# A change to a kernel

A Trainium2 kernel in Tile. Each change is traced through the code before it is run; then its result is given, and at the end why.

## The inputs

From the reference program:

~~~python
D_MODEL = 1024
BATCH = 1
SEQ = 512
DEPTH = 2
CHUNK = 64
N_META = 16
N_HEADS_A = 8
HEAD_DIM = 64
D_A = N_HEADS_A * HEAD_DIM
N_IDX_HEADS = 8
IDX_DIM = HEAD_DIM
TOPK_MAX = 256
POOL_WINDOWS = (2, 4, 8, 16)
N_POOL_GROUPS = len(POOL_WINDOWS)
D_B = D_MODEL // 2
POOL_GROUP_DIM = D_B // N_POOL_GROUPS
Q_BLOCK = 128
ROPE_THETA = 10000.0
EPS = 1e-6
NEG_INF = -1e30
IN_WIDTHS = (D_A, HEAD_DIM, HEAD_DIM, D_A, D_B, D_B, N_IDX_HEADS * IDX_DIM, IDX_DIM, N_IDX_HEADS, 2 * D_MODEL)
D_IN = sum(IN_WIDTHS)
kernel_name = 'hybrid_dsa_pool_gated_block'
_drawn_inputs = setup_inputs
def setup_inputs(seed: int = 0) -> dict:
    key = jax.random.key(seed)
    ks = jax.random.split(key, 12)
    def nrm(k, shape, scale):
        return scale * jax.random.normal(k, shape, jnp.float32)
    return {
        'x': nrm(ks[0], (BATCH, SEQ, D_MODEL), 1.0),
        'meta_tokens': nrm(ks[1], (N_META, D_MODEL), 1.0),
        'norm_gain': 1.0 + nrm(ks[2], (DEPTH, D_MODEL), 0.05),
        'w_in': nrm(ks[3], (DEPTH, D_MODEL, D_IN), D_MODEL ** -0.5),
        'q_norm_gain': 1.0 + nrm(ks[4], (DEPTH, HEAD_DIM), 0.05),
        'k_norm_gain': 1.0 + nrm(ks[5], (DEPTH, HEAD_DIM), 0.05),
        'pool_w': nrm(ks[6], (DEPTH, N_POOL_GROUPS, POOL_GROUP_DIM, POOL_GROUP_DIM), POOL_GROUP_DIM ** -0.5),
        'pool_b': nrm(ks[7], (DEPTH, D_B), 0.02),
        'pool_scale': 1.0 + nrm(ks[8], (DEPTH, D_B), 0.1),
        'w_branch_a': nrm(ks[9], (DEPTH, D_A, D_MODEL), D_A ** -0.5),
        'w_branch_b': nrm(ks[10], (DEPTH, D_B, D_MODEL), D_B ** -0.5),
        'w_out': nrm(ks[11], (DEPTH, D_MODEL, D_MODEL), D_MODEL ** -0.5),
    }
def setup_inputs(seed=0):
    import zlib
    import numpy as np
    out = dict(_drawn_inputs(seed))
    spreads = {}
    factors = {'q_norm_gain': 8.0, 'k_norm_gain': 8.0, 'pool_b': 6.016}
    for name, (base, spread) in spreads.items():
        noise = np.random.default_rng([zlib.crc32(name.encode()), seed]).standard_normal(out[name].shape)
        drawn = base * np.exp(spread * noise) if base else spread * noise
        out[name] = jnp.asarray(drawn.astype(out[name].dtype))
    for name, factor in factors.items():
        out[name] = (out[name] * factor).astype(out[name].dtype)
    return out
~~~

## The kernel

This version passes the check below. Parts that the changes do not touch are left out, as marked.

~~~python
from collections import deque
from contextlib import ExitStack
import concourse.bass as bass
import concourse.tile as tile
from concourse import mybir
from concourse._compat import with_exitstack
F32 = mybir.dt.float32
F32R = mybir.dt.float32r
# ... lines 9 to 15 stand in the diff
NM = 16
NH = 8
HD = 64
EPS = 1e-6
BIG = 1e30
TAKEN = -3e38
# ... lines 22 to 51 stand in the diff
        chunks += [[(w_rows(w_a[l], c, 512), 0)] for c in (0, 512)]
        chunks += [[(w_rows(w_out[l], c, 256), 0)] for c in (0, 256, 512, 768)]
    W = {"load": 0, "prep": 0, "use": 0}
# ... lines 55 to 69 left out
    def w_prep_enqueue():
# ... lines 71 to 79 left out
        def step(s):
            r = raws[c][s]
            a, b = s * kt // 2, (s + 1) * kt // 2
            act.copy(hi[:, a:b], r)
            dve.tensor_sub(lo[:, a:b], r, f(hi[:, a:b]))
            if s == 1:
                del raws[c]
# ... lines 87 to 95 stand in the diff
        w_prep_enqueue()
        return w
    pend = deque()
    fill = deque()
    count = [0]
    rate = [1]
    def later(fn, n=2):
        pend.append((count[0] + n, fn))
    def pump(n=1):
        for _ in range(n):
            while fill:
                try:
                    next(fill[0])
# ... lines 109 to 116 stand in the diff
        for p in due:
# ... lines 118 to 169 stand in the diff
        gk = tmp.tile([128, 64], F32, tag="gk", name="gk", bufs=1)
        gp.tensor_scalar(gk, gains[:, 1, l], -0.125, None, op0=OP.mult)
        gq = gains[:, 0, l]
        def bc(g):
            return g[:, None, :].to_broadcast([128, 5, 64])
# ... lines 175 to 186 stand in the diff
    HT = {}
    def norm_half(l, hf, rstd):
        a, n = (0, HB) if hf == 0 else (HB, T - HB)
        rb = bank("a")
        for t in ((0, 1, 2) if hf == 0 else (3, 4)):
            s, m = TOK[t]
            pe.transpose(rb[:, s - a:s - a + m], rstd[:m, t:t + 1].to_broadcast([m, 128]), ident[:m, :m])
        hi = one.tile([128, KT, n], F32R, tag=f"h{hf}hi", name=f"h{hf}hi")
        lo = one.tile([128, KT, n], F32R, tag=f"h{hf}lo", name=f"h{hf}lo")
        HT[hf] = (hi, lo)
        for k in range(KT):
            t = tmp.tile([128, HB], F32, tag="tt", name="t", bufs=6)
            dve.scalar_tensor_tensor(t[:, :n], res[:, k, a:a + n], parT[:, l * 8 + k:l * 8 + k + 1], rb[:, :n],
                                     op0=OP.mult, op1=OP.mult)
            act.copy(hi[:, k], t[:, :n])
            (gp if k % 2 else dve).tensor_sub(lo[:, k], t[:, :n], f(hi[:, k]))
    def tok_group(t, w):
        s, m = TOK[t]
        hf = 0 if t <= 2 else 1
        o = s - hf * HB
        hi, lo = HT[hf]
        ps = bank("d")
        for k in range(KT):
            for j, (h, ww) in enumerate(((hi, w[0]), (hi, w[1]), (lo, w[0]))):
                pe.matmul(ps[:m, :256], h[:, k, o:o + m], ww[:, k, :], start=k == 0 and j == 0,
                          stop=k == KT - 1 and j == 2)
        return ps
    def dense(w, mt_, hf, o, n, rhs, kt=KT):
        ps = bank("d")
        hi, lo = rhs
        wh, wl = w
        for k in range(kt):
            lh, ll = wh[:, k, mt_ * 128:(mt_ + 1) * 128], wl[:, k, mt_ * 128:(mt_ + 1) * 128]
            for j, (a, b) in enumerate(((lh, hi), (lh, lo), (ll, hi))):
                pe.matmul(ps[:, :n], a, b[:, k, o:o + n], start=k == 0 and j == 0, stop=k == kt - 1 and j == 2)
        return ps
    def swapped(ap, h):
        return ap.rearrange("p (h a d) -> p h a d", h=h, a=2)[:, :, ::-1, :]
    def kv_post(l, t, ps):
        s, m = TOK[t]
        p2 = ps[:m, :256].rearrange("p (g c) -> p g c", g=2)[:, :, 0:64]
        sq = tmp.tile([128, 64], F32, tag="tt", name="sq", bufs=6)
        ss = small(1, "ss")
        act.activation(sq[:m], ps[:m, 0:64], AF.Square, accum_out=ss[:m])
        rk = small(1, "rk")
        inv_rms(rk[:m], ss[:m], HD)
# ... lines 233 to 261 stand in the diff
        t1 = tmp.tile([128, HB], F32, tag="tt", name="t1", bufs=6)
        t2 = tmp.tile([128, HB], F32, tag="tt", name="t2", bufs=6)
        v1 = t1[:m, :256].rearrange("p (h d) -> p h d", h=4)
        if normed:
            sq = tmp.tile([128, HB], F32, tag="tt", name="sq", bufs=6)
            act.activation(sq[:m, :256], ps[:m, :256], AF.Square)
            ss = small(4, "ss4")
            dve.tensor_reduce(ss[:m], sq[:m, :256].rearrange("p (h d) -> p h d", h=4), axis=AX.X, op=OP.add)
            rq = small(4, "rq")
# ... lines 271 to 277 stand in the diff
        gp.tensor_tensor(t1[:m, :256], t1[:m, :256], t2[:m, :256], op=OP.add)
        if normed:
            dve.tensor_tensor(v1, v1, rq[:m, :, None].to_broadcast([m, 4, 64]), op=OP.mult)
        qs = tmp.tile([128, 4, 128], F32R, tag="P", name="qs", bufs=3)
# ... lines 282 to 302 stand in the diff
                SC[i] = tmp.tile([128, n], F32, tag=f"sc{i}", name=f"sc{i}", bufs=1)
                dve.tensor_scalar(SC[i], r[:, :n], wsg[:, i, 0:1], 0.0, op0=OP.mult, op1=OP.add)
            else:
                dve.scalar_tensor_tensor(SC[i], r[:, :n], wsg[:, i, h:h + 1], SC[i], op0=OP.mult, op1=OP.add)
            yield
        if g == 1:
            dve.memset(SC[i][0:64, n - 64:n], -BIG)
    def topk_steps(tiles):
        for rnd in range(16):
# ... lines 312 to 321 stand in the diff
            dve.tensor_scalar(SC[i], SC[i], TAKEN, BIG, op0=OP.not_equal, op1=OP.mult)
            if i == 0:
                dve.memset(SC[0][0:64, n - 64:n], BIG)
# ... lines 325 to 416 stand in the diff
            tp = bank("d" if k % 2 else "a")
            for t in ts_:
                s, m = TOK[t]
# ... lines 420 to 454 stand in the diff
                    dst = qm[:, 4 * g:4 * g + 4, :]
                else:
# ... lines 457 to 468 stand in the diff
            for mi in range(2):
                j = 2 * c + mi
                for hf, a, n, o in halves:
                    ps = dense(w, mi, hf, o, n, HT[hf])
                    th = tmp.tile([128, HB], F32, tag="tt", name="th", bufs=6)
# ... lines 474 to 479 stand in the diff
        mlo = one.tile([128, 4, T], F32R, tag="Alo", name="mlo")
        def mix(j, u, pj, l=l, pw=pw, sb=sb, mhi=mhi, mlo=mlo, halves=halves):
            for hf, a, n, o in halves:
                ps = bank("a")
                pe.matmul(ps[:, :n], pw[:, j, :], pj[:, 16 + a:16 + a + n], start=True, stop=True)
                b = parT[:, 16 + 4 * l + j:17 + 4 * l + j]
                s = psc[:, 4 * l + j:4 * l + j + 1]
                d = sb[:, j, a:a + n]
                dve.scalar_tensor_tensor(d, ps[:, :n], b, d, op0=OP.add, op1=OP.mult)
# ... lines 489 to 499 stand in the diff
                    act.copy(u[:, 16 + a:16 + a + n], ps[:, :n])
                    group_done()
                cur, spare = u, None
# ... lines 503 to 509 stand in the diff
                wnd = float(2 << j)
# ... lines 511 to 517 stand in the diff
            for mi in range(2):
                j = j0 + mi
                if dst is None:
                    ta[j] = tmp.tile([128, T], F32, tag="B", name="ta", bufs=9)
                for hf, a, n, o in halves:
                    ps = dense(w, mi, hf, o, n, HT[hf])
# ... lines 524 to 548 stand in the diff
            w = chunk()
            for mi in range(4):
                j = 4 * c + mi
                for hf, a, n, o in halves:
                    ps = dense(w, mi, hf, a, n, (mhi, mlo), kt=4)
                    d = zb[:, j, a:a + n]
# ... lines 555 to 569 stand in the diff
            Z[hf] = (one.tile([128, KT, nn], F32R, tag=f"h{hf}hi", name=f"z{hf}hi"),
                     one.tile([128, KT, nn], F32R, tag=f"h{hf}lo", name=f"z{hf}lo"))
        for c in range(2):
            w = chunk()
            for mi in range(4):
                j = 4 * c + mi
                for hf, a, n, o in halves:
                    ps = dense(w, mi, hf, a, n, (ahi, alo), kt=4)
                    d = ta[j][:, a:a + n]
                    dve.scalar_tensor_tensor(d, d, 1.0, ps[:, :n], op0=OP.add, op1=OP.mult)
                    dve.tensor_add(d, d, zb[:, j, a:a + n])
                    act.copy(Z[hf][0][:, j, o:o + n], d)
# ... lines 582 to 608 stand in the diff
                    pe.matmul(sp[:m, t:t + 1], sq[:, s:s + m], ones, start=True, stop=True)
# ... lines 610 to 616 stand in the diff
                for t in range(1, 5):
                    s, m = TOK[t]
                    hf = 0 if t <= 2 else 1
                    o = s - hf * HB
                    tp = bank("a")
                    for b in range(2):
                        pe.transpose(tp[:, b * 128:(b + 1) * 128], res[:, 2 * c + b, s:s + 128], ident)
                    rt = tmp.tile([128, HB], F32, tag="tt", name="rt", bufs=6)
                    act.copy(rt[:, :256], tp[:, :256])
                    hi, lo = Z[hf]
                    ps = bank("d")
                    for k in range(KT):
                        for jj, (h, ww) in enumerate(((hi, w[0]), (hi, w[1]), (lo, w[0]))):
                            pe.matmul(ps[:, :256], h[:, k, o:o + m], ww[:, k, :], start=k == 0 and jj == 0,
                                      stop=k == KT - 1 and jj == 2)
                    ot = tmp.tile([128, HB], F32, tag="tt", name="ot", bufs=6)
# ... lines 633 to 640 stand in the diff
    0x3dcccccd, 0x3d99940d, 0x3d6655c2, 0x3d2cba15, 0x3d0186e3, 0x3cc2434f, 0x3c91ad39, 0x3c5a7bf2,
    0x3c23d70a, 0x3bf5b9b0, 0x3bb8449c, 0x3b8a2e77, 0x3b4f3e38, 0x3b1b690d, 0x3ae91528, 0x3aaec98e,
    0x3a83126f, 0x3a44948c, 0x3a136a16, 0x39dd1725, 0x39a5cb60, 0x3978a815, 0x393a7753, 0x390bd472]
def _tables():
    import numpy as np
    inv = np.array(_INV_FREQ, np.uint32).view(np.float32)
    ang = (np.arange(T, dtype=np.float32)[:, None] * inv[None, :]).astype(np.float64)
# ... lines 648 to 661 stand in the diff
    import concourse.bacc as bacc
# ... lines 663 to 669 stand in the diff
    args.append(nc.dram_tensor("out_0_dram", _OUT, F32, kind="ExternalOutput").ap())
    with tile.TileContext(nc) as tc:
        tile_block(tc, *args)
    r = run_bass_kernel_spmd(nc, [arrays], core_ids=[0])
    return r.results[0]["out_0_dram"]
~~~

## The check

Each version is built for the chip and then run in the instruction-level simulator with its race detector on. The run must end, and the outputs must be finite and agree with the reference within bounds. A version can fail by a data race, a semaphore race, a deadlock, NaN or inf, wrong values, a read of memory that it has not written, or a refusal by the build. The simulator fills memory that was never written with NaN and refuses most reads of bytes that still belong to an earlier tile. Tile gives a tile its slot at its first write; tiles of one tag take their slots in the order in which the code first writes them, while other ready work may be reordered; a deadlock over slots is found when the kernel is built. The race detector takes semaphore waits and drains, with what follows from them, as order. Queue order serves between TensorE's matmuls and transposes, except in the row-tile case below; on another engine it does not order a compute instruction's write after an earlier compute instruction's read, whatever the distance. It also counts as data races, when nothing orders them, two engines on one PSUM bank and 32-partition quadrant, reads included; two matmuls from different row tiles of one tiling mode into one bank and quadrant; and two Pool instructions in which different Q7 cores both read or both write the same 16 partitions, the cores being counted from each operand's start partition. A wait on an engine's compute instruction covers its earlier compute instructions. Most reads of SBUF or PSUM bytes last written under another tensor's name are refused, padding included.

## Change 1, to the kernel above

~~~diff
--- before.py
+++ after.py
@@ -9,7 +9,8 @@
 AF = mybir.ActivationFunctionType
 OP = mybir.AluOpType
 AX = mybir.AxisListType
-MANUAL = True
+def mark(label):
+    pass
 D = 1024
 KT = D // 128
 T = 528
@@ -22,30 +23,35 @@
 IDX_SCALE = (NH ** -0.5) * (HD ** -0.5)
 TOK = [(0, 16), (16, 128), (144, 128), (272, 128), (400, 128)]
 HB = 272
+NCOL = 968
+LB = 6
+LAG = 1
+R_TOPK = 1.25
+S_TOPK = 1
+R_ATT = 1.05
 NK = [144, 272, 400, 528]
 KPARTS = [[(0, 272)], [(0, 272)], [(0, 400)], [(0, 272), (272, 256)]]
 @with_exitstack
-def tile_block(ctx: ExitStack, tc: tile.TileContext, x, meta, norm_g, w_in, qn_g, kn_g, pool_w, pool_b, pool_s,
-               w_a, w_b, w_out, c_tab, out):
+def tile_block(ctx: ExitStack, tc: tile.TileContext, x, meta, w_in, pool_w, w_a, w_b, w_out, rows, hgain, c_tab, out):
     nc = tc.nc
     pe, act, dve, gp = nc.tensor, nc.scalar, nc.vector, nc.gpsimd
     one = ctx.enter_context(tc.tile_pool(name="one", bufs=1))
     wpool = ctx.enter_context(tc.tile_pool(name="wpool", bufs=2))
     tmp = ctx.enter_context(tc.tile_pool(name="tmp", bufs=2))
     psum = ctx.enter_context(tc.tile_pool(name="psum", bufs=4, space=bass.MemoryType.PSUM))
-    if MANUAL:
-        ctx.enter_context(tc.manual_schedule())
+    ctx.enter_context(tc.manual_schedule(engines={mybir.EngineType.PE}))
     def f(ap):
         return ap.bitcast(F32)
-    def bank(tag):
-        return psum.tile([128, 512], F32, tag=tag, name=tag)
+    BANKS = {"d": 3, "a": 4, "v": 1}
+    def bank(tag, dt=F32):
+        return psum.tile([128, 512], dt, tag=tag, name=tag, bufs=BANKS[tag])
     def w_rows(w, c0, cols):
         return w.rearrange("(k p) e -> p k e", p=128)[:, :, c0:c0 + cols]
     chunks = []
     for l in range(2):
         wi = w_rows(w_in[l], 0, w_in.shape[2])
         chunks.append([(wi[:, :, 512:640], 0), (wi[:, :, 2688:2816], 128)])
-        order = [2176, 2432, 0, 256, 1664, 1920, 1152, 1408, 3784, 640, 896, 4040, 4296, 4552]
+        order = [2176, 2432, 1664, 1920, 1408, 1152, 0, 640, 896, 256, 3784, 4040, 4296, 4552]
         chunks += [[(wi[:, :, c:c + 256], 0)] for c in order]
         chunks += [[(w_rows(w_b[l], c, 512), 0)] for c in (0, 512)]
         chunks += [[(wi[:, :, c:c + 256], 0)] for c in (2760, 3016, 3272, 3528)]
@@ -87,9 +93,11 @@
                 w_load()
         prep_q.append(lambda: step(0))
         prep_q.append(lambda: step(1))
-    def chunk():
+    def flush_prep():
         while prep_q:
             prep_q.popleft()()
+    def chunk():
+        flush_prep()
         c = W["use"]
         W["use"] += 1
         w = ready.pop(c)
@@ -109,8 +117,17 @@
                     break
                 except StopIteration:
                     fill.popleft()
+    credit = [0.0]
+    anchors = deque()
+    def last_dve():
+        for ins in reversed(nc.cur_bb.bb.instructions):
+            if ins.engine == mybir.EngineType.DVE:
+                return ins
     def group_done():
         count[0] += 1
+        anchors.append(last_dve())
+        if len(anchors) > LAG + 1:
+            anchors.popleft()
         if prep_q:
             prep_q.popleft()()
         due = [p for p in pend if p[0] <= count[0]]
@@ -118,52 +135,61 @@
             pend.remove(p)
         for p in due:
             p[1]()
-        pump(rate[0])
+        credit[0] += rate[0]
+        n = int(credit[0])
+        credit[0] -= n
+        pump(n)
     def flush():
         while pend:
             pend.popleft()[1]()
     def drain():
         while fill:
             pump()
-    consts = one.tile([128, 832], F32, name="consts")
+    warm = one.tile([128, 1], F32, name="warm")
+    ones = one.tile([128, 1], F32, name="ones")
+    dve.memset(ones, 1.0)
+    act.activation(warm, ones, AF.Exp)
+    consts = one.tile([128, NCOL], F32, name="consts")
     par = one.tile([32, 128], F32, name="par")
     gains = one.tile([128, 2, 2, 64], F32, name="gains")
     xt = one.tile([128, 4, D], F32, tag="C", name="xt")
     mt = one.tile([16, D], F32, tag="Alo", name="mt")
-    nc.scalar.dma_start(mt, meta)
-    for t in range(2):
-        nc.scalar.dma_start(xt[:, t, :], x[0, t * 128:(t + 1) * 128, :])
-    nc.sync.dma_start(consts[:, :128], c_tab[:, :128])
+    dma = nc.sync.dma_start
+    dma(consts[:, :328], c_tab[:, :328])
+    dma(mt, meta)
+    dma(xt[:, 0, :], x[0, 0:128, :])
+    dma(par, rows)
+    dma(xt[:, 1, :], x[0, 128:256, :])
     w_load()
     for t in range(2, 4):
-        nc.scalar.dma_start(xt[:, t, :], x[0, t * 128:(t + 1) * 128, :])
-    gp.dma_start(par[0:16], norm_g.rearrange("l (k p) -> (l k) p", p=128))
-    gp.dma_start(par[16:24], pool_b.rearrange("l (k p) -> (l k) p", p=128))
-    gp.dma_start(par[24:32], pool_s.rearrange("l (k p) -> (l k) p", p=128))
-    gp.dma_start(consts[:, 128:], c_tab[:, 128:])
-    gp.dma_start(gains[:, 0], bass.AP(tensor=qn_g.tensor, offset=qn_g.offset, ap=[[0, 128], [64, 2], [1, 64]]))
-    gp.dma_start(gains[:, 1], bass.AP(tensor=kn_g.tensor, offset=kn_g.offset, ap=[[0, 128], [64, 2], [1, 64]]))
+        dma(xt[:, t, :], x[0, t * 128:(t + 1) * 128, :])
+    dma(consts[:, 328:], c_tab[:, 328:])
+    dma(gains, bass.AP(tensor=hgain.tensor, offset=hgain.offset, ap=[[0, 128], [128, 2], [64, 2], [1, 64]]))
     w_load()
     ident = consts[:, 0:128]
-    ctab = consts[:, 128:448].rearrange("p (t d) -> p t d", t=5)
-    stab = consts[:, 448:768].rearrange("p (t d) -> p t d", t=5)
-    rect = consts[:, 768:832].rearrange("p (g c) -> p g c", g=4)
-    ones = one.tile([128, 1], F32, name="ones")
-    dve.memset(ones, 1.0)
+    rect = consts[:, 128:192].rearrange("p (g c) -> p g c", g=4)
+    repl = consts[:16, 192:320]
+    hmask = consts[:, 320:328]
+    ctab = consts[:, 328:648].rearrange("p (t d) -> p t d", t=5)
+    stab = consts[:, 648:968].rearrange("p (t d) -> p t d", t=5)
+    identr = one.tile([128, 128], F32R, name="identr")
+    act.copy(identr, ident)
     mhalf = one.tile([128, 1], F32, name="mhalf")
     dve.memset(mhalf, -0.5)
     parT = one.tile([128, 32], F32, name="parT")
     psc = one.tile([128, 8], F32, name="psc")
     res = one.tile([128, KT, T], F32, name="res")
-    KK = one.tile([128, 4, T], F32R, name="KK")
+    KK = one.tile([128, 2, T], F32R, name="KK")
+    KI = {}
     V = one.tile([128, 4, 64], F32, name="V")
     VM = one.tile([16, 64], F32, name="VM")
     wab = one.tile([128, 4, NH], F32, name="wab")
     wsg = one.tile([128, 4, NH], F32, name="wsg")
     Cq = one.tile([128, 5, 64], F32, name="Cq")
     Sq = one.tile([128, 5, 64], F32, name="Sq")
-    CK = one.tile([128, 5, 2, 64], F32, name="CK")
-    SK = one.tile([128, 5, 2, 64], F32, name="SK")
+    Ck = one.tile([128, 5, 64], F32, name="Ck")
+    Sk = one.tile([128, 5, 64], F32, name="Sk")
+    BV = one.tile([128, 4, 2, 64], F32, name="BV")
     def small(n, name):
         return tmp.tile([128, n], F32, tag=f"sm{n}", name=name, bufs=6)
     def tables(l):
@@ -175,12 +201,9 @@
         def sw(g):
             return g.rearrange("p (a d) -> p a d", a=2)[:, None, ::-1, :].to_broadcast([128, 5, 2, 32])
         s4 = stab.rearrange("p t (a d) -> p t a d", a=2)
-        gp.tensor_tensor(CK[:, :, 0, :], ctab, bc(gk), op=OP.mult)
-        gp.tensor_tensor(SK[:, :, 0, :].rearrange("p t (a d) -> p t a d", a=2), s4, sw(gk), op=OP.mult)
-        gp.tensor_copy(CK[:, :, 1, :], ctab)
-        gp.tensor_copy(SK[:, :, 1, :], stab)
-        gp.tensor_tensor(Cq, ctab, bc(gq), op=OP.mult)
-        gp.tensor_tensor(Sq.rearrange("p t (a d) -> p t a d", a=2), s4, sw(gq), op=OP.mult)
+        for tab, g, w in ((Ck, gk, Sk), (Cq, gq, Sq)):
+            gp.tensor_tensor(tab, ctab, bc(g), op=OP.mult)
+            gp.tensor_tensor(w.rearrange("p t (a d) -> p t a d", a=2), s4, sw(g), op=OP.mult)
     def inv_rms(o, i, n):
         gp.tensor_scalar(o, i, 1.0 / n, EPS, op0=OP.mult, op1=OP.add)
         gp.tensor_tensor(o, o, mhalf[:o.shape[0], :1].to_broadcast(list(o.shape)), op=OP.pow)
@@ -233,29 +256,38 @@
         t1 = tmp.tile([128, HB], F32, tag="tt", name="t1", bufs=6)
         t2 = tmp.tile([128, HB], F32, tag="tt", name="t2", bufs=6)
         v1 = t1[:m, :128].rearrange("p (g d) -> p g d", g=2)
-        dve.tensor_tensor(v1, p2, CK[:m, t], op=OP.mult)
-        dve.tensor_tensor(t2[:m, :128].rearrange("p (g a d) -> p g a d", g=2, a=2),
-                          p2.rearrange("p g (a d) -> p g a d", a=2)[:, :, ::-1, :],
-                          SK[:m, t].rearrange("p g (a d) -> p g a d", a=2), op=OP.mult)
+        for g, (C, S) in enumerate(((Ck, Sk), (ctab, stab))):
+            dve.tensor_tensor(v1[:, g], p2[:, g], C[:m, t], op=OP.mult)
+            dve.tensor_tensor(t2[:m, 64 * g:64 * g + 64].rearrange("p (a d) -> p a d", a=2),
+                              p2[:, g].rearrange("p (a d) -> p a d", a=2)[:, ::-1, :],
+                              S[:m, t].rearrange("p (a d) -> p a d", a=2), op=OP.mult)
         if t:
-            act.copy(V[:, t - 1, :], ps[:, 64:128])
+            act.activation(V[:, t - 1, :], ps[:, 64:128], AF.Copy, scale=0.5)
             act.activation(wab[:, t - 1], ps[:, 192:200], AF.Abs, scale=IDX_SCALE)
             act.activation(wsg[:, t - 1], ps[:, 192:200], AF.Sign)
         else:
-            act.copy(VM, ps[:m, 64:128])
+            act.activation(VM, ps[:m, 64:128], AF.Copy, scale=0.5)
+            def meta_values():
+                rp = bank("a")
+                pe.matmul(rp[:, :64], repl, VM, start=True, stop=True)
+                for h in range(NH):
+                    dve.tensor_scalar(BV[:, h // 2, h % 2, :], rp[:, :64], hmask[:, h:h + 1], None, op0=OP.mult)
+            later(meta_values, 3)
         dve.tensor_add(t1[:m, :128], t1[:m, :128], t2[:m, :128])
         dve.tensor_scalar(t1[:m, :64], t1[:m, :64], rk[:m], None, op0=OP.mult)
         ks = tmp.tile([128, 4, 128], F32R, tag="P", name="ks", bufs=3)
         k4 = ks[:m].rearrange("p (g a) (b d) -> p g a b d", g=2, b=2)
         b1 = v1[:, :, None, :].to_broadcast([m, 2, 2, 64])
-        dve.tensor_copy(k4[:, :, 0], b1)
+        act.copy(k4[:, :, 0], b1)
         dve.tensor_sub(k4[:, :, 1], b1, f(k4[:, :, 0]))
         def trans():
-            tp = bank("a")
+            tp = bank("a", F32R)
             for j in range(4):
-                pe.transpose(tp[:, j * 128:j * 128 + m], f(ks[:m, j, :]), ident[:m, :m])
-            act.copy(KK[:, :, s:s + m], tp.rearrange("p (j c) -> p j c", j=4)[:, :, :m])
-        later(trans)
+                pe.transpose(tp[:, j * 128:j * 128 + m], ks[:m, j, :], identr[:m, :m])
+            t4 = f(tp).rearrange("p (g j c) -> p g j c", g=2, j=2)
+            act.copy(KK[:, :, s:s + m], t4[:, 0, :, :m])
+            act.copy(KI[0][:, :, s:s + m], t4[:, 1, :, :m])
+        later(trans, 4)
     def q_post(t, ps, normed, dst):
         s, m = TOK[t]
         p3 = ps[:m, :256].rearrange("p (h d) -> p h d", h=4)
@@ -271,7 +303,7 @@
             inv_rms(rq[:m], ss[:m], HD)
             C, S = Cq[:m, t], Sq[:m, t]
         else:
-            C, S = CK[:m, t, 1], SK[:m, t, 1]
+            C, S = ctab[:m, t], stab[:m, t]
         dve.tensor_tensor(v1, p3, C[:, None, :].to_broadcast([m, 4, 64]), op=OP.mult)
         dve.tensor_tensor(t2[:m, :256].rearrange("p (h a d) -> p h a d", h=4, a=2), swapped(ps[:m, :256], 4),
                           S.rearrange("p (a d) -> p a d", a=2)[:, None, :, :].to_broadcast([m, 4, 2, 32]), op=OP.mult)
@@ -282,21 +314,21 @@
         act.copy(qs[:m, :, 0:64], v1)
         dve.tensor_sub(qs[:m, :, 64:128], v1, f(qs[:m, :, 0:64]))
         def trans():
-            tp = bank("a")
+            tp = bank("a", F32R)
             for h in range(4):
-                pe.transpose(tp[:, h * 128:h * 128 + m], f(qs[:m, h, :]), ident[:m, :m])
-            act.copy(dst, tp.rearrange("p (h c) -> p h c", h=4)[:, :, :m])
-        later(trans)
+                pe.transpose(tp[:, h * 128:h * 128 + m], qs[:m, h, :], identr[:m, :m])
+            act.copy(dst, f(tp).rearrange("p (h c) -> p h c", h=4)[:, :, :m])
+        later(trans, 4)
     SC = {}
     def index_steps(i, g, qS):
         n = NK[i]
         for hh in range(4):
             h = 4 * g + hh
-            r = tmp.tile([128, 544], F32, tag="L", name="r", bufs=5)
+            r = tmp.tile([128, 544], F32, tag="L", name="r", bufs=LB)
             for o, w in KPARTS[i]:
                 ps = bank("a")
-                pe.matmul(ps[:, :w], qS[:, hh, :], KK[:, 2, o:o + w], start=True, stop=False)
-                pe.matmul(ps[:, :w], qS[:, hh, :], KK[:, 3, o:o + w], start=False, stop=True)
+                pe.matmul(ps[:, :w], qS[:, hh, :], KI[0][:, 0, o:o + w], start=True, stop=False)
+                pe.matmul(ps[:, :w], qS[:, hh, :], KI[0][:, 1, o:o + w], start=False, stop=True)
                 e = min(w, n - o)
                 act.activation(r[:, o:o + e], ps[:, :e], AF.Relu, scale=wab[:, i, h:h + 1])
             if h == 0:
@@ -312,10 +344,12 @@
             m8 = {}
             for i in tiles:
                 m8[i] = small(8, "m8")
-                dve.max(m8[i], SC[i])
+                with tc.issue_after(anchors[0]):
+                    dve.max(m8[i], SC[i])
             yield
             for i in tiles:
-                dve.match_replace(SC[i], m8[i], SC[i], TAKEN)
+                with tc.issue_after(anchors[0]):
+                    dve.match_replace(SC[i], m8[i], SC[i], TAKEN)
             yield
         for i in tiles:
             n = NK[i]
@@ -325,92 +359,130 @@
         yield
     QS = {}
     SIL = {}
-    def attn_steps(i, g):
-        n = NK[i]
-        qS = QS[i, g]
-        L, mn, sm, rs = [], small(4, "mn"), small(4, "sm"), small(4, "rs")
-        for hh in range(4):
-            lt = tmp.tile([128, 544], F32, tag="L", name="lt", bufs=5)
-            L.append(lt)
-            for pi, (o, w) in enumerate(KPARTS[i]):
-                ps = bank("a")
-                pe.matmul(ps[:, :w], qS[:, hh, :], KK[:, 0, o:o + w], start=True, stop=False)
-                pe.matmul(ps[:, :w], qS[:, hh, :], KK[:, 1, o:o + w], start=False, stop=True)
-                e = min(w, n - o)
-                dve.tensor_tensor_reduce(lt[:, o:o + e], ps[:, :e], SC[i][:, o:o + e], 1.0,
-                                         3e38 if pi == 0 else mn[:, hh:hh + 1], op0=OP.add, op1=OP.min,
-                                         accum_out=mn[:, hh:hh + 1])
-            act.activation(lt[:, :n], lt[:, :n], AF.Exp, scale=-1.0, bias=mn[:, hh:hh + 1],
-                           accum_out=sm[:, hh:hh + 1])
+    split_q = []
+    def attention(ensure):
+        st, pvs, pms = {}, {}, {}
+        def logits(u):
+            i, j = divmod(u, 4)
+            n = NK[i]
+            mn, sm, rs = small(2, "mn"), small(2, "sm"), small(2, "rs")
+            if j == 0:
+                ensure(i)
+                pms[i] = tmp.tile([128, NH, 16], F32, tag="pm", name="pm")
+            L = []
+            for hh in range(2):
+                h = 2 * j + hh
+                qS = QS[i, h // 4][:, h % 4, :]
+                lt = tmp.tile([128, 544], F32, tag="L", name="lt", bufs=LB)
+                L.append(lt)
+                for pi, (o, w) in enumerate(KPARTS[i]):
+                    ps = bank("a")
+                    pe.matmul(ps[:, :w], qS, KK[:, 0, o:o + w], start=True, stop=False)
+                    pe.matmul(ps[:, :w], qS, KK[:, 1, o:o + w], start=False, stop=True)
+                    e = min(w, n - o)
+                    dve.tensor_tensor_reduce(lt[:, o:o + e], ps[:, :e], SC[i][:, o:o + e], 1.0,
+                                             3e38 if pi == 0 else mn[:, hh:hh + 1], op0=OP.add, op1=OP.min,
+                                             accum_out=mn[:, hh:hh + 1])
+                act.activation(lt[:, :n], lt[:, :n], AF.Exp, scale=-1.0, bias=mn[:, hh:hh + 1],
+                               accum_out=sm[:, hh:hh + 1])
+            dve.reciprocal(rs, sm)
+            for hh in range(2):
+                act.activation(L[hh][:, 16:n], L[hh][:, 16:n], AF.Copy, scale=rs[:, hh:hh + 1])
+                dve.tensor_scalar(pms[i][:, 2 * j + hh, :], L[hh][:, 0:16], rs[:, hh:hh + 1], None, op0=OP.mult)
+            st[u] = L
+        def turn(u):
+            i = u // 4
+            L = st[u]
+            pts = []
+            for b0 in range(1, i + 2, 2):
+                bs = [b for b in (b0, b0 + 1) if b <= i + 1]
+                tp = bank("a")
+                for x_, b in enumerate(bs):
+                    for p in range(2):
+                        c = (2 * x_ + p) * 128
+                        pe.transpose(tp[:, c:c + 128], L[p][:, TOK[b][0]:TOK[b][0] + 128], ident)
+                pt = tmp.tile([128, 4, 128], F32, tag="P", name="pt", bufs=3)
+                act.copy(pt[:, :2 * len(bs)], tp[:, :256 * len(bs)].rearrange("p (a c) -> p a c", c=128))
+                pts.append((bs, pt))
+            st[u] = pts
+        def values(u):
+            i, j = divmod(u, 4)
+            if j == 0:
+                pvs[i] = bank("v")
+            for bs, pt in st.pop(u):
+                for x_, b in enumerate(bs):
+                    for p in range(2):
+                        pe.matmul(pvs[i][64 * p:64 * p + 64, j * 128:(j + 1) * 128], V[:, b - 1, :],
+                                  pt[:, 2 * x_ + p, :], start=j == 0 and b == 1, stop=False, skip_group_check=True)
+        def meta_turn(i):
+            tp = bank("a")
+            pe.transpose(tp[:, :128], pms[i].rearrange("p h c -> p (h c)"), ident)
+            pt = tmp.tile([128, 128], F32, tag="ptm", name="ptm", bufs=1)
+            act.copy(pt, tp[:, :128])
+            pms[i] = pt
+        def meta_values(i):
+            for j in range(4):
+                pe.matmul(pvs[i][:, j * 128:(j + 1) * 128], BV[:, j].rearrange("p a d -> p (a d)"), pms[i],
+                          start=False, stop=True, skip_group_check=True)
+            s = TOK[i + 1][0]
+            dst = SIL["a"][:, :, s:s + 128]
+            dve.tensor_tensor(dst, pvs[i].rearrange("p (a c) -> p a c", a=4), dst, op=OP.mult)
+            split_q.append((s, 128))
+        for u in range(-2, 17):
+            if u + 2 < 16:
+                logits(u + 2)
+            if u >= 1:
+                values(u - 1)
+                if u % 4 == 0:
+                    meta_values(u // 4 - 1)
             yield
-        dve.reciprocal(rs, sm)
-        for hh in range(4):
-            dve.tensor_scalar(L[hh][:, :n], L[hh][:, :n], rs[:, hh:hh + 1], 0.5, op0=OP.mult, op1=OP.mult)
-        yield
-        pv = bank("a")
-        prev = None
-        def pvmm(b, pt):
-            k = 16 if b == 0 else 128
-            for p in range(2):
-                pe.matmul(pv[64 * p:64 * p + 64, :256], VM if b == 0 else V[:, b - 1, :],
-                          pt[:k, p].rearrange("p a c -> p (a c)"), start=b == 0, stop=b == i + 1)
-        for b in range(i + 2):
-            s, m = TOK[b]
-            tp = bank("a")
-            for hh in range(4):
-                c = (hh % 2) * 2 + hh // 2
-                pe.transpose(tp[:m, c * 128:(c + 1) * 128], L[hh][:, s:s + m], ident)
-            pt = tmp.tile([128, 2, 2, 128], F32, tag="P", name="pt", bufs=3)
-            src = tp[:m].rearrange("p (a b c) -> p a b c", a=2, b=2)
-            if b % 2:
-                act.copy(pt[:m], src)
-            else:
-                dve.tensor_copy(pt[:m], src)
-            if prev:
-                pvmm(*prev)
-            prev = (b, pt)
+            if 0 <= u < 16:
+                turn(u)
+                if u % 4 == 3:
+                    meta_turn(u // 4)
             yield
-        pvmm(*prev)
-        s = TOK[i + 1][0]
-        dst = SIL["a"][:, 2 * g:2 * g + 2, s:s + 128]
-        dve.tensor_tensor(dst, pv[:, :256].rearrange("p (a c) -> p a c", a=2), dst, op=OP.mult)
-        yield
     def meta_attn(qm):
         ps = bank("a")
         q = qm.rearrange("p h c -> p (h c)")
         pe.matmul(ps[:, :16], q, KK[:, 0, 0:16], start=True, stop=False)
         pe.matmul(ps[:, :16], q, KK[:, 1, 0:16], start=False, stop=True)
         mn, sm = small(1, "mmn"), small(1, "msm")
-        lt = tmp.tile([128, 544], F32, tag="L", name="lt", bufs=5)
+        lt = tmp.tile([128, 544], F32, tag="L", name="lt", bufs=LB)
         dve.tensor_reduce(mn, ps[:, :16], axis=AX.X, op=OP.min)
         act.activation(lt[:, :16], ps[:, :16], AF.Exp, scale=-1.0, bias=mn, accum_out=sm)
         yield
         rs = small(1, "mrs")
         dve.reciprocal(rs, sm)
-        dve.tensor_scalar(lt[:, :16], lt[:, :16], rs, 0.5, op0=OP.mult, op1=OP.mult)
+        dve.tensor_scalar(lt[:, :16], lt[:, :16], rs, None, op0=OP.mult)
         yield
         tp = bank("a")
         pe.transpose(tp[:16, :128], lt[:, :16], ident)
         pt = tmp.tile([128, 4, 2, 16], F32, tag="P", name="pt", bufs=3)
         dve.tensor_copy(pt[:16], tp[:16, :128].rearrange("p (a b c) -> p a b c", a=4, b=2))
         yield
-        pv = bank("a")
+        pv = bank("v")
         for p in range(2):
             pe.matmul(pv[64 * p:64 * p + 64, :64], VM, pt[:16, :, p, :], start=True, stop=True)
         dst = SIL["a"][:, :, 0:16]
         dve.tensor_tensor(dst, pv[:, :64].rearrange("p (a c) -> p a c", a=4), dst, op=OP.mult)
+        split_q.append((0, 16))
         yield
     ss0 = one.tile([128, 5], F32, name="ss0")
     rstd = one.tile([128, 5], F32, name="rstd0")
     dve.memset(ss0, 1.0)
     junk = one.tile([128, D], F32, tag="Ahi", name="junk")
+    junk2 = one.tile([128, D], F32, tag="D", name="junk2")
     def x_half(hf):
         a, n = (0, HB) if hf == 0 else (HB, T - HB)
         ts_ = (0, 1, 2) if hf == 0 else (3, 4)
         for t in ts_:
             s, m = TOK[t]
             src = mt if t == 0 else xt[:, t - 1, :]
-            act.activation(junk[:m], src, AF.Square, accum_out=ss0[:m, t:t + 1])
+            if t:
+                act.activation(junk[:m], src, AF.Square, accum_out=ss0[:m, t:t + 1])
+            else:
+                dve.scalar_tensor_tensor(junk2[:m], src, 1.0, src, op0=OP.mult, op1=OP.mult,
+                                         accum_out=ss0[:m, t:t + 1])
         c = slice(0, 3) if hf == 0 else slice(3, 5)
         inv_rms(rstd[:, c], ss0[:, c], D)
         for k in range(KT):
@@ -420,35 +492,56 @@
                 src = mt if t == 0 else xt[:, t - 1, :]
                 pe.transpose(tp[:, s - a:s - a + m], src[:, k * 128:(k + 1) * 128], ident[:m, :m])
             (act.copy if k % 2 else dve.tensor_copy)(res[:, k, a:a + n], tp[:, :n])
+    mark("start")
     tp = bank("a")
     pe.transpose(tp[:, :32], par, ident[:32, :32])
     dve.tensor_copy(parT, tp[:, :32])
     dve.tensor_scalar(psc, parT[:, 24:32], 0.5, None, op0=OP.mult)
-    tables(0)
     w_prep_enqueue()
     x_half(0)
+    flush_prep()
     norm_half(0, 0, rstd)
-    x_half(1)
-    norm_half(0, 1, rstd)
+    def second_half():
+        x_half(1)
+        tables(0)
+        norm_half(0, 1, rstd)
+    hooks = {2: second_half}
     for l in range(2):
         full = [(0, 0, HB, 0), (1, HB, T - HB, 0)]
         halves = full if l == 0 else [(0, 16, HB - 16, 16), (1, HB, T - HB, 0)]
+        mark(f"{l}kv")
+        wk = chunk()
+        flush_prep()
         w = chunk()
-        rate[0] = 1
-        for t in range(5):
-            kv_post(l, t, tok_group(t, w))
+        KI[0] = one.tile([128, 2, T], F32R, tag="C", name="KI")
+        rate[0] = 3
+        held = []
+        def index_queries(t, g, w):
+            qi = tmp.tile([128, 4, 128], F32R, tag="B", name="qi", bufs=9)
+            q_post(t, tok_group(t, w), False, qi)
+            later(lambda: fill.append(index_steps(t - 1, g, qi)), 5)
+        for e, (what, t) in enumerate((("k", 0), ("k", 1), ("k", 2), ("q", 1), ("q", 2), ("k", 3), ("k", 4),
+                                       ("q", 3), ("q", 4))):
+            if e in hooks:
+                hooks[e]()
+            if what == "k":
+                held.append((t, tok_group(t, wk)))
+                if l or t >= 2:
+                    for tt, ps in held:
+                        kv_post(l, tt, ps)
+                    held.clear()
+            else:
+                index_queries(t, 0, w)
             group_done()
-        rate[0] = 3
-        for g in range(2):
-            w = chunk()
-            for t in range(1, 5):
-                qi = tmp.tile([128, 4, 128], F32R, tag="B", name="qi", bufs=9)
-                q_post(t, tok_group(t, w), False, qi)
-                later(lambda i=t - 1, g=g, qi=qi: fill.append(index_steps(i, g, qi)), 3)
-                group_done()
+        mark(f"{l}qidx")
+        w = chunk()
+        for t in range(1, 5):
+            index_queries(t, 1, w)
+            group_done()
         if l == 0:
             qm = one.tile([128, NH, 16], F32R, name="qm")
-        for g in range(2):
+        def queries(g):
+            mark(f"{l}q")
             w = chunk()
             for t in range(0 if l == 0 else 1, 5):
                 if t == 0:
@@ -457,12 +550,7 @@
                     dst = QS[t - 1, g] = tmp.tile([128, 4, 128], F32R, tag="B", name="qq", bufs=9)
                 q_post(t, tok_group(t, w), True, dst)
                 group_done()
-        flush()
-        if l == 0:
-            tables(1)
-        drain()
-        rate[0] = 2
-        fill.append(topk_steps([0, 1, 2, 3]))
+        mark(f"{l}gate_b")
         sb = one.tile([128, 4, T], F32, tag="D", name="silb")
         for c in range(2):
             w = chunk()
@@ -474,6 +562,7 @@
                     act.activation(th[:, :n], ps[:, :n], AF.Tanh, scale=0.5)
                     dve.scalar_tensor_tensor(sb[:, j, a:a + n], th[:, :n], 1.0, ps[:, :n], op0=OP.add, op1=OP.mult)
                     group_done()
+        mark(f"{l}u_b")
         pw = one.tile([128, 4, 128], F32, tag="pw", name="pw")
         nc.sync.dma_start(pw, pool_w[l].rearrange("g c d -> c g d"))
         mhi = one.tile([128, 4, T], F32R, tag="Ahi", name="mhi")
@@ -489,11 +578,15 @@
                 act.activation(mhi[:, j, a:a + n], d, AF.Copy, scale=s)
                 dve.scalar_tensor_tensor(mlo[:, j, a:a + n], d, s, f(mhi[:, j, a:a + n]), op0=OP.mult,
                                          op1=OP.subtract)
-        for c in range(2):
+        drain()
+        rate[0] = R_TOPK
+        fill.append(topk_steps([0, 1]))
+        fill.append(topk_steps([2, 3]))
+        for c in (1, 0):
             w = chunk()
-            for mi in range(2):
+            for mi in (1, 0):
                 j = 2 * c + mi
-                u = tmp.tile([128, 544], F32, tag="L", name="u", bufs=5)
+                u = tmp.tile([128, 544], F32, tag="L", name="u", bufs=LB)
                 gp.memset(u[:, 0:16], 0.0)
                 for hf, a, n, o in full:
                     ps = dense(w, mi, hf, o, n, HT[hf])
@@ -503,7 +596,7 @@
                 for e in range(j + 1):
                     d = 1 << e
                     lo_ = 2 * d - 1
-                    nxt = spare if spare is not None else tmp.tile([128, 544], F32, tag="L", name="us", bufs=5)
+                    nxt = spare if spare is not None else tmp.tile([128, 544], F32, tag="L", name="us", bufs=LB)
                     gp.tensor_tensor(nxt[:, lo_:544], cur[:, lo_:544], cur[:, lo_ - d:544 - d], op=OP.add)
                     spare = cur if cur is not u else None
                     cur = nxt
@@ -511,7 +604,25 @@
                 gp.tensor_tensor(cur[:, 16:32], cur[:, 16:32], rect[:, j, :], op=OP.mult)
                 dve.scalar_tensor_tensor(cur[:, 16:544], cur[:, 16:544], 1.0 / wnd, u[:, 16:544], op0=OP.mult,
                                          op1=OP.subtract)
-                later(lambda j=j, u=u, cur=cur: mix(j, u, cur), 3)
+                later(lambda j=j, u=u, cur=cur: mix(j, u, cur), 4)
+        queries(0)
+        mark(f"{l}gate_a")
+        sa = one.tile([128, 4, T], F32, tag="D", name="sila")
+        SIL["a"] = sa
+        for c in range(2):
+            w = chunk()
+            for mi in range(2):
+                j = 2 * c + mi
+                for hf, a, n, o in halves:
+                    ps = dense(w, mi, hf, o, n, HT[hf])
+                    th = tmp.tile([128, HB], F32, tag="tt", name="th", bufs=6)
+                    act.activation(th[:, :n], ps[:, :n], AF.Tanh, scale=0.5)
+                    dve.scalar_tensor_tensor(sa[:, j, a:a + n], th[:, :n], 1.0, ps[:, :n], op0=OP.add, op1=OP.mult)
+                    group_done()
+        queries(1)
+        if l == 0:
+            tables(1)
+        mark(f"{l}mergeb")
         zb = one.tile([128, KT, T], F32, tag="C", name="zb")
         ta = {}
         def merge(w, j0, dst):
@@ -524,25 +635,28 @@
                     act.activation(ta[j][:, a:a + n] if dst is None else dst[:, j, a:a + n], ps[:, :n], AF.Tanh,
                                    scale=0.5)
                     group_done()
-        merge(chunk(), 0, zb)
-        flush()
-        sa = one.tile([128, 4, T], F32, tag="D", name="sila")
-        SIL["a"] = sa
-        for c in range(2):
-            w = chunk()
-            for mi in range(2):
-                j = 2 * c + mi
-                for hf, a, n, o in halves:
-                    ps = dense(w, mi, hf, o, n, HT[hf])
-                    th = tmp.tile([128, HB], F32, tag="tt", name="th", bufs=6)
-                    act.activation(th[:, :n], ps[:, :n], AF.Tanh, scale=0.5)
-                    dve.scalar_tensor_tensor(sa[:, j, a:a + n], th[:, :n], 1.0, ps[:, :n], op0=OP.add, op1=OP.mult)
-                    group_done()
-        if l == 0:
-            fill.append(meta_attn(qm))
-        for i in range(4):
-            for g in range(2):
-                fill.append(attn_steps(i, g))
+        w = chunk()
+        merge(w, 0, zb)
+        sel = list(fill)
+        fill.clear()
+        def both():
+            def select(n):
+                while n and sel:
+                    try:
+                        next(sel[0])
+                        n -= 1
+                    except StopIteration:
+                        sel.pop(0)
+            if l == 0:
+                yield from meta_attn(qm)
+            part = 0.0
+            for _ in attention(lambda i: select(-1) if i == 2 else None):
+                part += S_TOPK
+                select(int(part))
+                part -= int(part)
+                yield
+        fill.append(both())
+        rate[0] = R_ATT
         for c in range(1, 4):
             merge(chunk(), 2 * c, zb)
         for c in range(2):
@@ -555,15 +669,20 @@
                     dve.scalar_tensor_tensor(d, d, 1.0, ps[:, :n], op0=OP.add, op1=OP.mult)
                     if hf:
                         group_done()
+        ahi = one.tile([128, 4, T], F32R, tag="Ahi", name="ahi")
+        alo = one.tile([128, 4, T], F32R, tag="Alo", name="alo")
+        def splits():
+            while split_q:
+                a, n = split_q.pop(0)
+                act.copy(ahi[:, :, a:a + n], sa[:, :, a:a + n])
+                dve.tensor_sub(alo[:, :, a:a + n], sa[:, :, a:a + n], f(ahi[:, :, a:a + n]))
+        mark(f"{l}mergea")
         for c in range(4):
             merge(chunk(), 2 * c, None)
+            splits()
         drain()
-        ahi = one.tile([128, 4, T], F32R, tag="Ahi", name="ahi")
-        alo = one.tile([128, 4, T], F32R, tag="Alo", name="alo")
-        for hf, a, n, o in halves:
-            for j in range(4):
-                act.copy(ahi[:, j, a:a + n], sa[:, j, a:a + n])
-                dve.tensor_sub(alo[:, j, a:a + n], sa[:, j, a:a + n], f(ahi[:, j, a:a + n]))
+        splits()
+        mark(f"{l}y_a")
         Z = {}
         for hf, a, n, o in halves:
             nn = HB if hf == 0 else T - HB
@@ -582,27 +701,25 @@
                     gp.tensor_sub(Z[hf][1][:, j, o:o + n], d, f(Z[hf][0][:, j, o:o + n]))
                     if hf:
                         group_done()
+        mark(f"{l}w_out")
         if l == 0:
-            sq = tmp.tile([128, 544], F32, tag="L", name="sqs", bufs=5)
+            sq = tmp.tile([128, 544], F32, tag="L", name="sqs", bufs=LB)
             rstd = one.tile([128, 5], F32, name="rstd1")
             mm = one.tile([128, 5], F32, name="msq")
             dve.memset(mm, 1.0)
-            for c in range(4):
-                w = chunk()
-                for mi in range(2):
-                    j = 2 * c + mi
-                    for hf, a, n, o in halves:
-                        ps = dense(w, mi, hf, o, n, Z[hf])
-                        d = res[:, j, a:a + n]
-                        dve.scalar_tensor_tensor(d, ps[:, :n], 0.5, d, op0=OP.mult, op1=OP.add)
-                        if j == 0:
-                            act.activation(sq[:, a:a + n], d, AF.Square)
-                        else:
-                            t = tmp.tile([128, HB], F32, tag="tt", name="tq", bufs=6)
-                            act.activation(t[:, :n], d, AF.Square)
-                            gp.tensor_tensor(sq[:, a:a + n], sq[:, a:a + n], t[:, :n], op=OP.add)
-                        group_done()
-            for hf in range(2):
+            def out_group(w, mi, j, halves):
+                for hf, a, n, o in halves:
+                    ps = dense(w, mi, hf, o, n, Z[hf])
+                    d = res[:, j, a:a + n]
+                    dve.scalar_tensor_tensor(d, ps[:, :n], 0.5, d, op0=OP.mult, op1=OP.add)
+                    if j == 0:
+                        act.activation(sq[:, a:a + n], d, AF.Square)
+                    else:
+                        t = tmp.tile([128, HB], F32, tag="tt", name="tq", bufs=6)
+                        act.activation(t[:, :n], d, AF.Square)
+                        gp.tensor_tensor(sq[:, a:a + n], sq[:, a:a + n], t[:, :n], op=OP.add)
+                    group_done()
+            def stats(hf):
                 sp = bank("a")
                 for t in ((0, 1, 2) if hf == 0 else (3, 4)):
                     s, m = TOK[t]
@@ -610,7 +727,21 @@
                     dve.tensor_copy(mm[:m, t:t + 1], sp[:m, t:t + 1])
                 c = slice(0, 3) if hf == 0 else slice(3, 5)
                 inv_rms(rstd[:, c], mm[:, c], D)
-                norm_half(1, hf, rstd)
+            for c in range(2):
+                w = chunk()
+                for mi in range(2):
+                    out_group(w, mi, 2 * c + mi, halves)
+            w2 = chunk()
+            flush_prep()
+            w3 = chunk()
+            for hs in (halves[:1], halves[1:]):
+                for c, w in ((2, w2), (3, w3)):
+                    for mi in range(2):
+                        out_group(w, mi, 2 * c + mi, hs)
+                if hs[0][0] == 0:
+                    later(lambda: stats(0), 1)
+                    later(lambda: norm_half(1, 0, rstd), 2)
+            hooks = {1: lambda: stats(1), 2: lambda: norm_half(1, 1, rstd)}
         else:
             for c in range(4):
                 w = chunk()
@@ -633,8 +764,7 @@
                     dve.scalar_tensor_tensor(ot[:, :256], ps[:, :256], 0.5, rt[:, :256], op0=OP.mult, op1=OP.add)
                     nc.sync.dma_start(out[0, s - 16:s + 112, c * 256:(c + 1) * 256], ot[:, :256])
                     group_done()
-_INS = ['x', 'meta_tokens', 'norm_gain', 'w_in', 'q_norm_gain', 'k_norm_gain', 'pool_w', 'pool_b', 'pool_scale',
-        'w_branch_a', 'w_branch_b', 'w_out']
+_INS = ['x', 'meta_tokens', 'w_in', 'pool_w', 'w_branch_a', 'w_branch_b', 'w_out']
 _OUT = (1, 512, 1024)
 _INV_FREQ = [
     0x3f800000, 0x3f3ff911, 0x3f0ff59a, 0x3ed7e89b, 0x3ea1e89b, 0x3e72d423, 0x3e361887, 0x3e088d77,
@@ -648,14 +778,16 @@
     cos, sin = np.cos(ang), np.sin(ang)
     c = np.concatenate([cos, cos], axis=1)
     s = np.concatenate([-sin, sin], axis=1)
-    tab = np.zeros((128, 832), np.float32)
+    tab = np.zeros((128, NCOL), np.float32)
     tab[:, :128] = np.eye(128)
-    for t, (a, n) in enumerate(TOK):
-        tab[:n, 128 + 64 * t:192 + 64 * t] = c[a:a + n]
-        tab[:n, 448 + 64 * t:512 + 64 * t] = s[a:a + n]
     for g in range(4):
         w = 2 << g
-        tab[:, 768 + 16 * g:784 + 16 * g] = w / np.minimum(np.arange(1, 17), w)
+        tab[:, 128 + 16 * g:144 + 16 * g] = w / np.minimum(np.arange(1, 17), w)
+    tab[:16, 192:320] = np.tile(np.eye(16), (1, 8))
+    tab[:, 320:328] = np.repeat(np.eye(8), 16, axis=0)
+    for t, (a, n) in enumerate(TOK):
+        tab[:n, 328 + 64 * t:392 + 64 * t] = c[a:a + n]
+        tab[:n, 648 + 64 * t:712 + 64 * t] = s[a:a + n]
     return tab
 def kernel(**inputs):
     import numpy as np
@@ -663,7 +795,10 @@
     from concourse.bass_utils import run_bass_kernel_spmd
     nc = bacc.Bacc("TRN2", target_bir_lowering=False, num_devices=1)
     arrays, args = {}, []
-    given = [(name, np.ascontiguousarray(inputs[name])) for name in _INS] + [("tables", _tables())]
+    given = [(name, np.ascontiguousarray(inputs[name])) for name in _INS]
+    rows = [np.asarray(inputs[n]).reshape(-1, 128) for n in ('norm_gain', 'pool_b', 'pool_scale')]
+    heads = [np.asarray(inputs[n]).reshape(-1) for n in ('q_norm_gain', 'k_norm_gain')]
+    given += [("rows", np.concatenate(rows)), ("head_gains", np.concatenate(heads)), ("tables", _tables())]
     for name, a in given:
         arrays[f"in_{name}_dram"] = a
         args.append(nc.dram_tensor(f"in_{name}_dram", a.shape, mybir.dt.from_np(a.dtype), kind="ExternalInput").ap())
~~~

### Trace

1. Hunks in order.
   - `mark` is a no-op; new constants include `NCOL`, `LB = 6`, `LAG` and the rates.
   - The manual schedule now covers PE only. PSUM tags become d 3, a 4, v 1. The chunk order changes.
   - `flush_prep`, fractional credit and `anchors` are added.
   - Loads move to `sync`. `consts` is repacked, and `identr`, `BV`, `Ck`/`Sk` and `KI` (tag C) are new.
   - `kv_post` and `q_post` transpose in F32R, with `later` at 4.
   - `topk_steps` uses `issue_after`. Attention becomes a three-stage pipeline by head pair.
   - `x_half` uses DVE and `junk2` for t=0. `second_half`, the hooks and `held` are added.
   - Pool groups run in reverse. `queries(g)` is split around gate_a. `both()`, `splits()`, `out_group` and `stats` are added.
   - The host side adds `rows`, `head_gains` and a new table.

2. Host data.
   - `rows` has 16+8+8 = 32 rows, matching `par`. `head_gains` has 256 values; steps [128,2],[64,2],[1,64] give q at index 0 and k at index 1.
   - The table holds ident 0:128, rect 128:192, repl 192:320, hmask 320:328, cos 328:648 and sin 648:968. The slices in the kernel agree, and so does the argument order.

3. Does each chunk reach its consumer? The calls take kv, 2176, 2432, 1664, 1920, 1408, 1152, 0, 640, 896, 256, 3784 and onward. The u loop runs `c in (1, 0)`, so 1408 serves j=3,2 and 1152 serves j=1,0. Queries take 0, gate_a takes 640 and 896, then queries take 256. All match.

4. Two chunks live together: `wk = chunk()`, `flush_prep()`, `w = chunk()`. Chunk 1 is prepared by the flush. Chunk 2's first write may need wk's slot, whose last reader is k4. No PE instruction up to k4 needs chunk 2, and ACT/DVE are not in manual order, so the copy is simply deferred. `w2`/`w3` have the same shape. The load lines are left out.

5. PSUM: 3+4+1 = 8 banks. For l=0, k0 and k1 are held in d, and then `second_half` runs with `bank("d" if k % 2 else "a")`. Is there a cycle? One d bank is free; each odd k is evacuated by `act.copy` before the next, and slots come from the free set. k2 then takes it, and `kv_post` releases all three. `tables(0)` precedes those `kv_post` calls.

6. Tag P has three slots while `later(trans, 4)` keeps tiles longer.
   - For l=0, ks0, ks1 and ks2 are posted at count 2 with transposes at 6. q1 (3), q2 (4) and k3 (5) want a fourth tile. PE runs tok_group for q1, q2 and k3, then the three transposes; none of them reads the blocked tiles.
   - The blocked posts hold three `t1` tiles of tag tt, under six, and their d banks are already read. k4 (count 6) waits on q1's transpose at 7, which follows tok_group(k4).
   - In general tile n waits on the transpose of n-3, emitted directly after tok_group(n). That is no cycle.

7. Are the index keys written? q1 is posted at 3, transposed at 7, and its steps are queued at 8. `KPARTS[0]` reads columns 0:272, needing k0, k1 and k2, written at 6. Tile 3 needs k4, transposed at 10; q4's steps are queued at 13. KI shares tag C with xt, but its first write is at 6, after `x_half(1)` at e=2. zb is first written long after `drain()`, which follows gate_b's 8 group_done calls, so no index generator is left in `pend`.

8. Tag L in the pool section. j=3 uses u plus two; j=2 uses u plus two, for six. `mix(3)` fires at j=1's second group_done, before j=1's `nxt`, and u is free after its last DVE read. `mix(0)` is due 4 counts later; for l=1 `queries(0)` has exactly 4 group_done calls, so sb (tag D) is read before sa is first written.

9. Is selection finished for attention tiles 0 and 1? Each top-k generator has 33 yields. l=1 counts 8+4+8+4+4 = 28 calls, times 1.25 = 35; l=0 counts 30, giving 37. Both exceed 33. For i=2, `ensure` runs `select(-1)`, which exhausts `sel`. The last QS transpose is due at N+3, within the merge's four calls.

10. Attention slots.
    - At step u, `logits(u+2)` takes two L tiles while u and u+1 hold four: six, equal to `LB`. `turn(u)` then frees two. `values(u-1)` precedes `turn(u)`, so at most two P tiles are live.
    - `meta_turn(i)` at 4i+3 precedes `meta_values(i)` at 4i+4, and `values(4i+4)` comes at step 4i+5, so the single v bank is drained first.
    - Tag B: at ta[j] in l=0, logits have reached about 8+j, freeing floor((9+j)/2) queries plus one spare. For j=7 that is 9 against 8 needed.

11. Could `start=j == 0 and b == 1` lose partial sums? The Trainium skill's PSUM page says a first matmul clears bits over the bank on the quadrants written. p=0 clears quadrants 0 and 1, p=1 clears 2 and 3, both before anything else in that bank. Later j columns find clear bits and overwrite, then add. `meta_values` adds over all 128 rows. K is 128 throughout, so there are no different row tiles.

12. Meta arithmetic. `repl` copies VM to row 16h+c, `hmask` keeps head h in `BV[:, h // 2, h % 2]`, and pms transposes to row 16h+c. Output partition 64a+d is head 2j+a. The 0.5 moves into V and VM, and the old 0.5 disappears from both normalisations. Consistent.

13. Layer turn. `stats(0)` and `norm_half(1, 0)` fire during the second-half output groups, which read only Z[1]; h0hi/h0lo are free. Hook 1 runs stats(1) and hook 2 writes h1 tiles; k0, k1 and k2 read half 0 only. sq holds one L slot until hook 1, before index steps. Ahi/Alo are rewritten by `splits()` after w_b has read mhi/mlo. In l=1 columns 0:16 of ahi are neither written nor read.

14. Operands. The F32R transposes take rounded tiles and `identr`, written by `act.copy`, into F32R banks read by ACT. DVE reads one PSUM operand at each new place. GpSimd gets none. The DVE `accum_out` on `scalar_tensor_tensor` must sum; the Trainium skill does not say which operator applies.

15. Space: one pool changes by about +32+544+512-4224-2560+2048 = -3648 bytes; tmp by +2176+1024+512+192 = +3904. Net growth is about 256 bytes. Raw weight tiles are left out, so no total can be formed.

16. Weighing. No certain fault was found. The riskiest new access is the P tile wait of step 6, closed by PE order `tok_group` then `trans` with nothing between depending on the blocked tile. Residual doubt lies in the DVE accumulation and the builder's handling of tight slots. The forecast is a pass.

Verdict before the run: it passes the check (chance of passing: 79 in 100).

### Result

The version passed the check.

## Why change 1 passed

A near version read memory that it had not written, or went out of bounds:

~~~text
RuntimeError: Attempt to read data for sbuf tensor Ck_111 (id: 29) accessed memory that's uninitialized
~~~

From that version to this one (the hunks that bear on the fault; 8 others are left out):

~~~diff
--- before.py
+++ after.py
@@ -515,8 +516,9 @@
         KI[0] = one.tile([128, 2, T], F32R, tag="C", name="KI")
         rate[0] = 3
+        held = []
         def index_queries(t, g, w):
             qi = tmp.tile([128, 4, 128], F32R, tag="B", name="qi", bufs=9)
             q_post(t, tok_group(t, w), False, qi)
-            later(lambda: fill.append(index_steps(t - 1, g, qi)), 3)
+            later(lambda: fill.append(index_steps(t - 1, g, qi)), 5)
         for e, (what, t) in enumerate((("k", 0), ("k", 1), ("k", 2), ("q", 1), ("q", 2), ("k", 3), ("k", 4),
                                        ("q", 3), ("q", 4))):
@@ -524,5 +526,9 @@
                 hooks[e]()
             if what == "k":
-                kv_post(l, t, tok_group(t, wk))
+                held.append((t, tok_group(t, wk)))
+                if l or t >= 2:
+                    for tt, ps in held:
+                        kv_post(l, tt, ps)
+                    held.clear()
             else:
                 index_queries(t, 0, w)
~~~

The riskiest point is the k-norm table in layer 0. `hooks = {2: second_half}` runs `tables(0)`, the first writer of `Ck` and `Sk`, only at e=2. `kv_post` reads `Ck` in `dve.tensor_tensor(v1[:, g], p2[:, g], C[:m, t], op=OP.mult)`.

The near version called `kv_post(l, t, tok_group(t, wk))` at once. At e=0 and e=1 it therefore read `Ck` before any line had written it, and the message names that tensor: `Ck_111 ... uninitialized`. The reading instruction is not named; the k0 post is likely, being the first reader in code order.

Here `held.append((t, tok_group(t, wk)))` keeps only the projections. `if l or t >= 2:` releases k0, k1 and k2 after the hook. In layer 1 the immediate post is sound, because `tables(1)` ran during layer 0.

Holding costs PSUM. Two of the three d banks stay occupied while `x_half(1)` uses `bank("d" if k % 2 else "a")`. The third bank serves each odd k in turn and then k2.

The deciding rule, that most reads need an earlier write, comes from the check and the message.

On a chip. No chip run of this version is shown, and a pass in the simulator leaves that open.

The trace in hindsight. The forecast was right. Step 5 decided it with "`tables(0)` precedes those `kv_post` calls", and it also counted the free d bank that the holding needs. Recounted: transposes due at 6 and 7, index steps queued at 8 and 13, 33 yields per top-k generator against 35 and 37 pumps, six L tiles, and a net growth of 256 bytes. Step 16 ranks the P tile wait as riskiest, while the near run failed at the `Ck` read; the trace gave that place one clause. The pass settles the builder doubt of step 16 and, for the simulator only, the accumulation doubt of step 14. Steps 4 and 15 rested partly on left-out weight-loading lines.

To carry over. When table setup moves into a hook inside a loop, list every iteration before the hook and check that none reads the table. When results are held back for the hook, count the PSUM banks they keep against what the hook itself takes.
